# A change to a kernel

A Trainium2 kernel in raw Bass. Each change is traced through the code before it is run; then its result is given, and at the end why.

## The inputs

From the reference program:

~~~python
D_MODEL = 1024
BATCH = 1
SEQ = 512
DEPTH = 2
GRID_W = 64
NA_HEADS = 4
NA_HEAD_DIM = 64
NA_KH = 8
NA_KW = 16
NA_QB = 16
MLA_HEADS = 4
MLA_Q_LORA = 256
MLA_KV_LORA = 128
MLA_NOPE = 64
MLA_ROPE = 32
MLA_V = 64
GQA_HEADS = 8
GQA_KV_HEADS = 2
GQA_HEAD_DIM = 64
N_BRANCHES = 3
FFN_HIDDEN = -(-8 * D_MODEL // (3 * 256)) * 256
Q_BLOCK = 128
ROPE_THETA = 10000.0
AXIAL_THETA = 10000.0
NORM_EPS = 1e-6
N_MOD = 6
DEPTH_2 = 1
CHUNK = 64
EPS = 1e-6
D_A = D_MODEL
CONV_A = 3
D_B = D_MODEL
LRU_HEADS = 16
LRU_BW = D_B // LRU_HEADS
CONV_B = 4
LRU_C = 8.0
D_C = D_MODEL
RWKV_HEAD = 64
RWKV_HEADS = D_C // RWKV_HEAD
R_W = 64
R_A = 64
R_V = 32
R_G = 128
LNX_EPS = RWKV_HEAD * 1e-5
D_FF = 4 * D_MODEL
N_BRANCH = 3
COLS_A = 3 * D_A
COLS_B = 2 * D_B
COLS_GATE = N_BRANCH * D_MODEL
COLS_C = 3 * D_C + R_W + R_A + R_G
N_IN = COLS_A + COLS_B + COLS_GATE + COLS_C
_drawn_inputs = setup_inputs
def setup_inputs(seed=0):
    out = dict(first_inputs(seed))
    for name, value in second_inputs(seed + 1).items():
        if name != "x":
            out[name + "_2"] = value
    return out
def setup_inputs(seed=0):
    import zlib
    import numpy as np
    out = dict(_drawn_inputs(seed))
    spreads = {}
    factors = {'norm_mix_g': 5.019,
     'na_rpb': 4.078,
     'mla_q_norm_g': 8.0,
     'mla_kv_norm_g': 7.279,
     'gqa_q_norm_g': 8.0,
     'gqa_k_norm_g': 8.0,
     'merge_b_2': 8.0,
     'lru_conv_b_2': 8.0,
     'lru_ba_2': 172.362,
     'lru_bi_2': 64.0,
     'rwkv_w2_2': 8.0,
     'rwkv_a0_2': 5.005,
     'rwkv_a2_2': 4.858,
     'rwkv_lnx_g_2': 4.56,
     'rwkv_lnx_b_2': 33.58}
    for name, (base, spread) in spreads.items():
        noise = np.random.default_rng([zlib.crc32(name.encode()), seed]).standard_normal(out[name].shape)
        drawn = base * np.exp(spread * noise) if base else spread * noise
        out[name] = __import__('jax').numpy.asarray(drawn.astype(out[name].dtype))
    for name, factor in factors.items():
        out[name] = (out[name] * factor).astype(out[name].dtype)
    return out
~~~

## The kernel

This version passes the check below. Parts that the changes do not touch are left out, as marked.

~~~python
from contextlib import ExitStack, contextmanager
import numpy as np
import concourse.bass as bass
from concourse import mybir
ALU = mybir.AluOpType
ACT = mybir.ActivationFunctionType
AX_X = mybir.AxisListType.X
F32 = mybir.dt.float32
F32R = mybir.dt.float32r
P = 128
S = 512
D = 1024
KD = D // P
DEPTH = 2
GRID = 64
BIAS_ROWS = 4 * 15 * 127
# ... lines 17 to 20 left out
RING = 4
T_IN, T_MLA, T_MERGE, T_OUT, T_GU, T_DOWN = 0, 16, 20, 20 + 4 * KD, 20 + 5 * KD, 20 + 5 * KD + 2 * KF
T_LAYER = T_DOWN + 3 * KD
T_B2 = DEPTH * T_LAYER
# ... lines 25 to 27 left out
T_USED = T_MLP + 64
T_TOTAL = -(-T_USED // RING) * RING
# ... lines 30 to 35 stand in the diff
    def slot(tile, col=0, cols=1024):
        slots.append((tile, col, cols))
    def add(kind, n, steps, last=True):
# ... lines 39 to 63 left out
    branch("mla", 1, 2, 2)
    for m in range(2, KD):
        gate("gb", 1, m)
        branch("mla", m, 2, 2)
    return prods, slots
PRODS, SLOTS = att_products()
PIDX = {(kind, n): p for p, (kind, n, _, _, _) in enumerate(PRODS)}
GATES = [(k, n) for k, n, *_ in PRODS if k in ("ga", "gb", "gc")]
GATE_OF = {"na": "ga", "gqa": "gc", "mla": "gb"}
# ... lines 73 to 78 stand in the diff
        for n, count in enumerate(fills(s)):
            at += [(s, n == 0)] * count
    out = [[] for _ in range(STEPS_ATT)]
    done = 0
    for p in range(FIRST, len(PRODS)):
        done += PRODS[p][2]
        if done <= len(at):
            s, early = at[done - 1]
# ... lines 87 to 92 left out
NORMS = {14: 0, 8: 1, 10: 2, 6: 3, 7: 4, 11: 5, 12: 6, 13: 7}
COMPACT = {10: (0, 2), 6: (8, 1), 7: (8, 1), 11: (12, 2), 12: (20, 2), 13: (28, 2)}
# ... lines 95 to 102 stand in the diff
G_GU, G_DOWN = G_OUT + KD, G_OUT + KD + 2 * KF
G_LAYER = G_DOWN + 3 * KD
G_B2 = DEPTH * G_LAYER + G_MORE
def mix_products():
    at = {kind: n for n, kind in enumerate(("xb", "k", "v", "r", "small", "ca", "gb", "g0", "xa", "ba", "g1", "g2"))}
    prods, slots = [], [(T_B2, 0, 1024), (T_B2 + 1, 0, 1024)]
    def full(kind, m):
        slots.append((T_B2 + 2 + T_M * m + at[kind], 0, 1024))
# ... lines 111 to 113 left out
        for kind in kinds:
# ... lines 115 to 120 left out
        for kind in ("xb", "ca", "gb", "g0"):
            full(kind, m)
        small(("wa", "wi"), m, 256)
        for kind in ("xa", "ba", "g1", "g2"):
# ... lines 125 to 145 left out
N_ADA = DEPTH * NMOD * KD
N_FIRST = 2 * KD
def modulation():
    due, after, starts, done = {}, [], {}, 0
# ... lines 150 to 164 left out
        after[n] = max(after[n], after[n - 1])
# ... lines 166 to 169 left out
RAW = [("tile", k_) for k_ in range(KD)]
# ... lines 171 to 195 left out
W_X = 34
# ... lines 197 to 202 left out
ACC, SC, PT, OB, SUM = 0, 2, 4, 6, 7
PAIR = SC
K_FACTOR, K_ROOT, KK, A_KK, DECAY, Y = 2, 3, 4, 5, 5, 6
SH_M, SC_M, G_M, SH_F, SC_F, G_F = (KD * i for i in range(NMOD))
V_MIX, V_FFN, V_CQ, V_CKV, V_GQ, V_GK, V_LAYER = 0, 8, 16, 18, 19, 20, 21
HALF_SWAP = list(range(16, 32)) + list(range(16))
class Count:
# ... lines 210 to 215 left out
    def at(self, var, coef):
# ... lines 217 to 228 left out
class Steps:
    def __init__(self, eng, sem, per_loop, passed):
        self.passed = passed
        self.eng, self.sem, self.at, self.per_loop = eng, sem, Count(0), per_loop
    def __call__(self, ins):
        ins.then_inc(self.sem, 1)
        self.at = self.at + 1
    def sync(self):
        self.eng.wait_ge(self.sem, self.at.value())
    @contextmanager
    def loop(self, name, n, start=0):
        per = self.per_loop.get(name, 0)
        self.eng.sem_inc(self.passed, 1)
        with self.eng.Fori(start, n) as i:
            before = self.at
# ... lines 244 to 246 left out
            made = self.at.const - base
            assert made == per, (name, made)
        self.at = before + (n - start) * per
# ... lines 250 to 252 left out
def three_passes(mm, out, w_hi, w_lo, r_hi, r_lo, first, last):
    mm(out, w_hi, r_hi, start=first, stop=False)
    mm(out, w_hi, r_lo, start=False, stop=False)
# ... lines 256 to 262 stand in the diff
        def sem(name):
            return ctx.enter_context(nc.semaphore(name))
        ps = ctx.enter_context(nc.psum_tensor("ps", [P, 8, S], F32))
        ident = sb("ident", [P, P])
        ones = sb("ones", [P, P])
        epsb = sb("epsb", [P, 6])
        vecx = sb("vecx", [P, W_X])
# ... lines 270 to 283 left out
        blk = sb("blk", [P, P])
        rt, rs, tmp, hf = (work[:, i, :] for i in range(4))
        region = ExitStack()
        with region:
            mod = sb("mod", [P, DEPTH * NMOD * KD], into=region)
# ... lines 289 to 296 stand in the diff
            with ExitStack() as r:
                oT = sb("oT", [P, 2, 8, S], F32R, into=r)
                with ExitStack() as r2:
                    pj = sb("pj", [P, 17, S], into=r2)
                    vt = sb("vt", [P, 3, 4, P], into=r2)
# ... lines 302 to 314 stand in the diff
                    mg = sb("mg", [P, 2, KD, S], F32R, into=r2)
# ... lines 316 to 321 stand in the diff
                first_mod = sb("first_mod", [P, KD, 2, D], into=r)
        passed = sem("passed")
        with ExitStack() as r:
# ... lines 325 to 327 left out
            with ExitStack() as r2:
                xaR = sb("xaR", [P, 2, S], F32R, into=r2)
                xgR = sb("xgR", [P, 2, S], F32R, into=r2)
# ... lines 331 to 342 left out
                sp = sb("sp", [P, 8, KD], into=r2)
# ... lines 344 to 361 left out
        s_x, s_vec, s_in = sem("s_x"), sem("s_vec"), sem("s_in")
        s_mod = [sem(f"s_mod{k}") for k in range(KD)]
        first_done = sem("first_done")
# ... lines 365 to 373 stand in the diff
        tile_used = sem("tile_used")
        ada_used = sem("ada_used")
# ... lines 376 to 384 left out
        vt_turned, vt_copied = sem("vt_turned"), sem("vt_copied")
        p_turned, p_copied = sem("p_turned"), sem("p_copied")
        rope_ready, mla_ready = sem("rope_ready"), sem("mla_ready")
        scores_ready, max_ready, probs_ready = sem("scores_ready"), sem("max_ready"), sem("probs_ready")
        exp_done, pv_done, ot_used = sem("exp_done"), sem("pv_done"), sem("ot_used")
# ... lines 390 to 411 left out
        def _(sp):
            sp.dma_start(cs[:], c.broadcast_to([P, D])).then_inc(s_c, 16)
            sp.dma_start(xT[:], x).then_inc(s_x, 16)
            def load(r):
                what, n = RAW[r]
                if r >= RING:
                    before, number = RAW[r - RING]
                    sp.wait_ge(ada_used if before == "mod" else tile_ready, number + 1)
                tile, col, cols = (n, 0, 1024) if what == "mod" else ring_source(n)
                if what == "tile" and n < KD:
                    at = N_ADA + tile
                    source = weights[at:at + 3, :, col:col + 2 * P].rearrange("m p n -> p m n")
                    sp.dma_start(raw[:, r % RING, 0:cols].rearrange("p (m n) -> p m n", m=3), source).then_inc(raw_ready[r % RING], 16)
                    return
                source = weights[tile if what == "mod" else N_ADA + tile, :, col:col + cols]
                sp.dma_start(raw[:, r % RING, 0:cols], source).then_inc(raw_ready[r % RING], 16)
            for k in range(KD):
                if k % 2 == 0:
                    load(k)
# ... lines 431 to 439 stand in the diff
                load(r)
            for k in range(0, KD, 2):
                sp.wait_ge(fin_ready, k + 2)
                sp.dma_start(out[:, k:k + 2, :], xT[:, k:k + 2, :]).then_inc(s_out, 16)
            sp.wait_ge(s_out, 16 * (KD // 2))
        @block.gpsimd
        def _(pool):
            for g in range(G_USED):
# ... lines 448 to 454 left out
                for first in range(0, cols, S):
                    part = slice(first, min(first + S, cols))
                    ins = nc.gpsimd.tensor_tensor(wR[:, u, 1, part], raw[:, r % RING, part], wR[:, u, 0, part], ALU.subtract)
                ins.then_inc(tile_ready, 1)
        @block.scalar
        def _(act):
            A = nc.scalar.activation
            done = Steps(act, act_done, {}, passed)
            for dst, src in ((adab, ada_b), (vl, vec1)):
                act.dma_start(dst[:], src).then_inc(s_vec, 16)
            act.wait_ge(s_pad, 1)
            act.dma_start(rows[:, 48:79], rpb).then_inc(s_rows, 16)
# ... lines 467 to 481 stand in the diff
                A(sq[:, q.mod(2), :], src, ACT.Square).then_inc(sq_ready, 1)
            def root(q, r, width, eps=0):
                act.wait_ge(sq_used, (q + (1 + C_UNIT)).value())
                act.wait_ge(root_used, (r + 1).value())
                A(rt, ps[:, SUM, :], ACT.Sqrt, bias=epsb[:, eps:eps + 1], scale=1.0 / width).then_inc(root_ready, 1)
            logs = []
            def inverse_root(q, r, width, eps=0):
                act.wait_ge(sq_used, (q + (1 + C_UNIT)).value())
                A(rt, ps[:, SUM, :], ACT.Ln, bias=epsb[:, eps:eps + 1], scale=1.0 / width).then_inc(log_ready, 1)
# ... lines 491 to 493 left out
                A(rs, rt, ACT.Exp, scale=-0.5).then_inc(root_ready, 1)
            def first_hi(g):
# ... lines 496 to 499 left out
                A(wR[:, u, 0, 0:cols], raw[:, r % RING, 0:cols], ACT.Copy).then_inc(hi_done, 1)
            def round_h(H, shift, with_bias=False):
# ... lines 502 to 504 left out
                for k in range(KD):
# ... lines 506 to 510 left out
                    A(hR[:, 0, k, :], full, ACT.Identity, bias=lm[:, shift + k:shift + k + 1]).then_inc(h_rounded, 1)
                    if with_bias and k == 2:
                        act.wait_ge(s_rows, 16)
                        act.dma_start(dram_bias.ap(), rows[:]).then_inc(s_rows, 16)
                    elif with_bias and k == 3:
# ... lines 516 to 522 stand in the diff
            def norm(q, r, p, first=False):
                for k in range(KD):
# ... lines 525 to 528 left out
                    if first and k in (1, 3):
# ... lines 530 to 533 left out
            for l in range(DEPTH):
                Q, R, PR, TI = 24 * l, R_LAYER * l, P_LAYER * l, G_LAYER * l + G_MORE
                norm(Count(Q), Count(R), Count(PR - KD), l == 0)
                round_h(2 * KD * l, SH_M, l == 0)
                def ended(p):
# ... lines 539 to 541 left out
                    elif l == 0 and p < FIRST:
                        act.wait_ge(tile_used, KD - 1 + p // 3)
                    elif last:
                        act.wait_ge(tile_used, TI + slot + 1)
# ... lines 546 to 556 stand in the diff
                    src, freed = ps[:, bank, :], bank_free[(PR + p) % 2]
                    if kind in GATE_OF:
                        return
                    ended(p)
                    if kind == "in":
                        if n in NORMS:
# ... lines 563 to 569 stand in the diff
                        A(pj[0:64, 4 + n, :], ps[0:64, bank, :], ACT.Copy).then_inc(freed, 1)
                    elif kind == "v":
                        A(pj[:, (8, 16)[n], :], src, ACT.Copy).then_inc(freed, 1)
                    else:
# ... lines 574 to 577 left out
                        A(sg[:, j % 2, :], src, ACT.Tanh, scale=0.5).then_inc(freed, 1)
                def roots(t):
# ... lines 580 to 585 left out
                    if t == 7:
                        A(rt[:, 0:8], ps[:, SUM, 0:8], ACT.Sqrt, bias=epsb[:, 0:1], scale=1.0 / 64)
                        A(rt[:, 8:12], ps[:, SUM, 8:12], ACT.Sqrt, bias=epsb[:, 0:1], scale=1.0 / 256).then_inc(root_ready, 1)
                    else:
                        A(rt[:, 12:36], ps[:, SUM, 12:36], ACT.Sqrt, bias=epsb[:, 0:1], scale=1.0 / 64).then_inc(root_ready, 1)
                for p in range(FIRST):
                    evacuate(p)
# ... lines 593 to 619 stand in the diff
                        turn(j)
                    for p, _ in ENDS[s]:
                        evacuate(p)
                    if s > 0:
                        for p, _ in ENDS[s - 1]:
# ... lines 625 to 630 left out
                def gate_tanh(i, j, bank):
                    act.wait_ge(act_ready, Count(j - 2 + C_UNIT + 1 + KF * l).at(i, 2).value())
                    act.wait_ge(tile_used, Count(TI + G_GU + 2 * j + 1).at(i, 4).value())
# ... lines 634 to 798 left out
        def _(pe):
# ... lines 800 to 887 left out
            for l in range(DEPTH):
                Q, R, PR, TI = 24 * l, R_LAYER * l, P_LAYER * l, G_LAYER * l + G_MORE
# ... lines 890 to 898 left out
                def dense(first, end):
                    for p in range(first, end):
                        kind, n, _, slot, last = PRODS[p]
# ... lines 902 to 916 left out
                        elif kind == "k":
                            slot_, bank = need_tile(Count(t)), claim(Count(PR + p))
                            col = 64 * (n % 2)
                            three_passes(MM, ps[0:64, bank, :], weight(slot_, 0, col, 64), weight(slot_, 1, col, 64),
                                         oT[:, 0, 7, :], oT[:, 1, 7, :], True, True).then_inc(signal, 1)
                            yield
                        elif kind == "v":
                            slot_, bank = need_tile(Count(t)), claim(Count(PR + p))
                            three_passes(MM, ps[:, bank, :], weight(slot_, 0, n * P), weight(slot_, 1, n * P),
# ... lines 926 to 942 stand in the diff
                    pe.wait_ge(root_ready, R + ROOT_OF[t])
                    pe.wait_ge(sq_ready, (q + 1).value())
                    src = sq[:, q.mod(2), :]
                    if t not in COMPACT:
                        MM(ps[:, SUM, :], (blk if t == 14 else ones)[:], src, start=True, stop=True).then_inc(sq_used, 1)
# ... lines 948 to 959 left out
                def scores(s):
                    b = s % 4
                    if s == NA:
                        evacuated(pe, Count(PR + 4))
                        evacuated(pe, Count(PR + 5))
                    elif GQA <= s < MLA and b == 0:
                        pe.wait_ge(rope_ready, 5 * l + (s - GQA) // 4 + 2)
                    elif s >= MLA and b == 0:
# ... lines 968 to 978 stand in the diff
                            q, k = pj[0:96, head, b * P:(b + 1) * P], pj[0:96, 4 + head, :]
                        pe.wait_ge(probs_ready, u - 1) if u > 1 else None
# ... lines 981 to 999 stand in the diff
                                    start=(kb == 0), stop=(kb == 3))
                    mm.then_inc(pv_done, 1)
                work_left = dense(2 if l else FIRST, P_OUT)
                def fill(n):
                    for _ in range(n):
                        next(work_left, None)
                if l:
                    pair_of_products((TI, TI + 1), H)
                    for p in range(2, FIRST):
                        fill(8)
                        if p < 4:
# ... lines 1011 to 1028 stand in the diff
                    for j in TURN_AT.get(s, ()):
                        turn(j)
                    fill(f2)
                    fill(f3)
                turn_probs(STEPS_ATT - 1)
                fill(3)
                times_v(STEPS_ATT - 1)
# ... lines 1036 to 1080 left out
            def mix_dense():
                for p, (kind, m, _, slot, last) in enumerate(MIX):
                    t, signal = G_B2 + slot, tile_used if last else part_ready
                    if kind in ("w", "a", "g", "wa", "wi"):
                        lo_, hi_, col, src = {"w": (0, 64, 0, xaR), "a": (64, P, 0, xaR), "g": (0, P, 1, xgR),
# ... lines 1086 to 1118 left out
            def block_of(left, right, bank, col, cc, half, h, at_half):
                at = cc * P + 64 * half
# ... lines 1121 to 1135 left out
            def pair(bank, col, cc, h, left, right, half, at_half):
# ... lines 1137 to 1330 left out
        def _(dve):
# ... lines 1332 to 1341 left out
            for j, e in enumerate((EPS, 0.0, LNX_EPS, EPS * EPS)):
                ins = V.memset(epsb[:, j:j + 1], e)
# ... lines 1344 to 1352 left out
            def modulate(first, n):
                for j in range(first, first + n):
# ... lines 1355 to 1357 left out
                    V.tensor_tensor_reduce(raw[:, r % RING, :], raw[:, r % RING, :], cs[:], 1.0, 0.0, ALU.mult, ALU.add,
                                           accum_out=mod[:, j:j + 1]).then_inc(ada_used, 1)
# ... lines 1360 to 1397 left out
            def add_square(q, k, last=KD - 2):
# ... lines 1399 to 1401 left out
                elif k > 1:
                    ins = V.tensor_tensor(tmp, sq[:, (q + k).mod(2), :], tmp, ALU.add)
# ... lines 1404 to 1408 left out
            def first_rows(k):
                dve.wait_ge(s_mod[k], 32)
                dve.sem_inc(passed, 1)
                for j, row in enumerate((SH_M + k, SC_M + k)):
                    V.tensor_tensor_reduce(first_mod[:, k, j, :], first_mod[:, k, j, :], cs[:], 1.0, 0.0, ALU.mult, ALU.add,
                                           accum_out=mod[:, row:row + 1]).then_inc(ada_used, 1)
                dve.wait_ge(ada_used, 2 * k + 2)
                both = slice(SH_M + k, SC_M + k + 1, SC_M - SH_M)
# ... lines 1417 to 1421 left out
            def first_tile(k):
                V.scalar_tensor_tensor((tmp, hf)[k % 2], xT[:, k, :], gs[:, 0, k:k + 1], rs, ALU.mult, ALU.mult
                                       ).then_inc(full_ready, 1)
                if k == KD - 1:
                    dve.wait_ge(full_ready, KD)
                    dve.sem_inc(root_used, 1)
            def first_low(k):
                dve.wait_ge(h_rounded, k + 1)
                V.scalar_tensor_tensor(hR[:, 1, k, :], (tmp, hf)[k % 2], lm[:, SH_M + k:SH_M + k + 1], hR[:, 0, k, :],
                                       ALU.add, ALU.subtract).then_inc(h_ready, 1)
# ... lines 1432 to 1438 left out
            for k in range(1, KD):
                if k > 1:
                    first_rows(k)
                first_tile(k)
# ... lines 1443 to 1449 stand in the diff
            for l in range(DEPTH):
                Q, R, PR, TI = 24 * l, R_LAYER * l, P_LAYER * l, G_LAYER * l + G_MORE
# ... lines 1452 to 1457 stand in the diff
                    take_modulation(l, 0, N_FIRST)
                    take_gain(0, SC_M, V_MIX)
# ... lines 1460 to 1468 stand in the diff
                    dve.wait_ge(tile_used, TI + PRODS[p][3] + 1)
                def post(p):
# ... lines 1471 to 1475 left out
                    if kind == "na":
# ... lines 1477 to 1515 left out
                def q_root(r, at, end, factors):
                    dve.wait_ge(root_ready, R + r + 1)
                    V.reciprocal(rq[:, at:end], rt[:, at:end]).then_inc(root_used, 1)
                    dve.wait_ge(root_used, R + r + 2)
                    for a, b, factor in factors:
                        v(V.tensor_scalar(rq[:, a:b], rq[:, a:b], factor, None, ALU.mult))
                    v.sync()
                def kr_rope():
                    evacuated(dve, Count(PR + PIDX["in", 9]))
                    dve.sem_inc(passed, 1)
                    v(V.stream_shuffle(hf[64:96, :], pj[64:96, 9, :], HALF_SWAP))
                    v.sync()
# ... lines 1528 to 1534 stand in the diff
                    v.sync()
                def q_rope(h):
                    evacuated(dve, Count(PR + PIDX["q", h]))
                    q1 = pj[64:96, h, :]
                    dve.sem_inc(passed, 1)
# ... lines 1540 to 1544 left out
                    ins = V.tensor_tensor(q1, q1, hf[64:96, :], ALU.add)
                    if h % 2:
                        ins.then_inc(mla_ready, 1)
# ... lines 1548 to 1566 left out
                def behind(s):
                    if s == 2:
                        rope(14)
                    elif s == 3:
                        latent(8, 7)
                    elif s == 4:
                        latent(6, 2)
                    elif s == 5:
                        latent(7, 3)
                    elif s == 6:
                        kr_rope()
# ... lines 1578 to 1591 stand in the diff
                            v.sync()
# ... lines 1593 to 1600 stand in the diff
                        V.tensor_scalar(prob[:, h, :], ps[:, SC + h, :], rinv[:, h:h + 1], None, ALU.mult).then_inc(probs_ready, 1)
                def outputs(s):
# ... lines 1603 to 1621 stand in the diff
                    behind(s)
                    if l == 0:
# ... lines 1624 to 1627 left out
                outputs(STEPS_ATT - 1)
# ... lines 1629 to 1686 left out
            TT, TS, STT = V.tensor_tensor, V.tensor_scalar, V.scalar_tensor_tensor
# ... lines 1688 to 1731 left out
            def masked(m, what, dst, src, mask, signal=True):
                dve.wait_ge(mat_ready, len(RW) * m + RW.index(what) + 1)
                ins = TT(dst, src, mask, ALU.mult)
# ... lines 1735 to 1744 left out
            def whole_mask(m, what, n):
                src = ps[:, 5:7, :].rearrange("p h (a n) -> p (h a) n", n=P)
# ... lines 1747 to 2104 left out
    half = np.arange(P) // 64
# ... lines 2106 to 2126 left out
    vecx = np.concatenate([columns(v) for v in (a["norm1_g_2"][0], a["norm2_g_2"][0], a["final_g_2"], mu[3 * D:], a["final_norm_g"])], 1)
# ... lines 2128 to 2143 left out
~~~

## The check

Each version is built for the chip and then run in the instruction-level simulator with its race detector on. The run must end, and the outputs must be finite and agree with the reference within bounds. A version can fail by a data race, a semaphore race, a deadlock, NaN or inf, wrong values, a read of memory that it has not written, or a refusal by the build. The simulator fills memory that was never written with NaN and refuses most reads of bytes that still belong to an earlier tile.

## Change 1, to the kernel above

~~~diff
--- before.py
+++ after.py
@@ -30,6 +30,13 @@
 FILL_IN = (14, 8, 10, 15, 6, 7, 9, 11, 12, 13)
 IN_ORDER = (4, 5, 0, 1, 2, 3) + FILL_IN
 NA, GQA, MLA, STEPS_ATT = 0, 8, 24, 32
+ATT = 28
+NA_COLS = 16
+BAND = 32
+BAND_AT = (0, 8, 24, 32)
+BAND_KIND = (0, 1, 1, 2)
+BAND_TABLE = (16, 8, 0)
+NA_WIDE = 48
 FIRST = 6
 def att_products():
     prods, slots = [], []
@@ -73,6 +80,10 @@
 BRANCH_OF = {g: b for b, g in GATE_OF.items()}
 def fills(s):
     return (4, 3, 3) if s < GQA else (3, 2, 1) if s < MLA - 1 else (2, 1, 1) if s < MLA else (5, 3, 4)
+def active(s):
+    return s >= GQA or s % 2 == 0
+def att(s):
+    return s - 4 if s >= GQA else s // 2
 def ends():
     out, at = [], []
     for s in range(STEPS_ATT):
@@ -95,8 +106,11 @@
 ROOT_OF = {14: 1, 8: 2, 10: 3, 6: 3, 7: 3, 11: 4, 12: 4, 13: 4}
 ROOT_LAST = {14, 8, 7, 13}
 R_LAYER = 6
-TURNS = ((0, 0, 4), (1, 1, 5), (2, 2, 15), (3, 0, 8), (4, 1, 16))
-TURN_AT = {4: (2,), 20: (3, 4)}
+TURNS = ((4, 0), (4, 1), (5, 0), (5, 1), (15, 0), (8, 0), (16, 0))
+N_TURNS = len(TURNS)
+TURN_AT = {1: (2, 3), 4: (4,), 20: (5, 6)}
+TURN_FREE = {2: 2, 3: 2, 4: 4, 5: 32, 6: 32}
+TURNED_BY = {0: 2, 2: 4, 4: 4, 8: 5, 24: 7}
 PARTS = sum(not last for *_, last in PRODS)
 G_MORE = KD - FIRST
 G_OUT = len(SLOTS)
@@ -256,7 +270,7 @@
     return mm(out, w_lo, r_hi, start=False, stop=last)
 def build(nc, x, c, weights, ada_b, vec1, rpb, vec2_in, vecx_in, tables1, out):
     dram_bias = nc.dram_tensor("bias_rows", (DEPTH * 4 * 15, 127), F32, kind="Internal")
-    dram_copies = nc.dram_tensor("bias_copies", (DEPTH, GRID, BIAS_ROWS), F32, kind="Internal")
+    dram_copies = nc.dram_tensor("bias_copies", (DEPTH, NA_COLS, BIAS_ROWS), F32, kind="Internal")
     with ExitStack() as ctx:
         def sb(name, shape, dt=F32, into=None):
             return (into or ctx).enter_context(nc.sbuf_tensor(name, shape, dt))
@@ -289,8 +303,8 @@
             adab = sb("adab", [P, DEPTH * NMOD * KD], into=region)
             vl = sb("vl", [P, DEPTH * V_LAYER], into=region)
             lvec = sb("lv", [P, V_LAYER], into=region)
-            colmask = sb("colmask", [P, GRID], into=region)
-            sb("to_block1", [P, 56], into=region)
+            colmask = sb("colmask", [P, 3, BAND], into=region)
+            sb("to_block1", [P, 24], into=region)
             tab = sb("tab", [P, 2, S], into=region)
             tabm = sb("tabm", [P, 2, S], into=region)
             cs = sb("cs", [P, D], into=region)
@@ -302,13 +316,14 @@
                     pT = sb("pT", [P, 2, 4, P], into=r2)
                     prob = sb("prob", [P, 2, S], into=r2)
                     sg = sq
-                    nmax = sb("nmax", [P, 2], into=r2)
-                    top = sb("top", [P, 2], into=r2)
-                    rsum = sb("rsum", [P, 2], into=r2)
-                    rinv = sb("rinv", [P, 2], into=r2)
+                    nmax = sb("nmax", [P, 4], into=r2)
+                    top = sb("top", [P, 4], into=r2)
+                    rsum = sb("rsum", [P, 4], into=r2)
+                    rinv = sb("rinv", [P, 4], into=r2)
                     rq = sb("rq", [P, 36], into=r2)
                     with ExitStack() as r3:
-                        bias = sb("bias", [P, 4, 14, GRID], into=r3)
+                        bias = sb("bias", [P, 4, 3, 8 * BAND], into=r3)
+                        vna = sb("vna", [P, 8, P], into=r3)
                     with ExitStack() as r3:
                         mgacc = sb("mgacc", [P, KD, S], into=r3)
                 with ExitStack() as r2:
@@ -316,6 +331,9 @@
             with ExitStack() as r:
                 act_f = sb("act_f", [P, 2, KF, S], F32R, into=r)
                 tg = sb("tg", [P, 2, S], into=r)
+            with ExitStack() as r:
+                sb("to_gqa_out", [P, 4, S], into=r)
+                rpb_wide = sb("rpb_wide", [P, 4, 8, NA_WIDE], into=r)
             with ExitStack() as r:
                 rows = sb("rows", [DEPTH * 60, 127], into=r)
                 ctanh = sb("ctanh", [P, D], into=r)
@@ -365,9 +383,10 @@
         m_full, m_rounded = sem("m_full"), sem("m_rounded")
         k_taken, v_taken = sem("k_taken"), sem("v_taken")
         s_tab = sem("s_tab")
+        s_mask = sem("s_mask")
         s_rows = sem("s_rows")
         s_pad = sem("s_pad")
-        s_bias = [sem(f"s_bias{i}") for i in range(2)]
+        s_bias = sem("s_bias")
         raw_ready = [sem(f"raw_ready{i}") for i in range(RING)]
         hi_done = sem("hi_done")
         tile_ready = sem("tile_ready")
@@ -431,9 +450,12 @@
                     load(k + 1)
                 for j, row in enumerate((SH_M + k, SC_M + k)):
                     sp.dma_start(first_mod[:, k, j, :], weights[row]).then_inc(s_mod[k], 16)
-            for dst, src in ((vecx, vecx_in), (colmask, tables1["colmask"]), (ident, tables1["ident"]),
-                             (blk, tables1["blk"])):
+            for dst, src in ((vecx, vecx_in), (ident, tables1["ident"]), (blk, tables1["blk"])):
                 sp.dma_start(dst[:], src).then_inc(s_in, 16)
+            for kind, n in ((0, 0), (1, 1), (2, 3)):
+                for row in range(8):
+                    sp.dma_start(colmask[16 * row:16 * row + 16, kind, :],
+                                 tables1["colmask"][16 * n:16 * n + 16, BAND_AT[n]:BAND_AT[n] + BAND]).then_inc(s_mask, 16)
             for dst, src in ((tab, tables1["axial"]), (tabm, tables1["rope"])):
                 sp.dma_start(dst[:], src).then_inc(s_tab, 16)
             for r in range(KD, len(RAW)):
@@ -467,15 +489,15 @@
             act.wait_ge(s_c, 16)
             A(ctanh[:], cs[:], ACT.Tanh, scale=0.5).then_inc(cs_tanh, 1)
             def copy_rows(l):
-                act.dma_start(bass.AP(dram_copies, GRID * BIAS_ROWS * l, [[BIAS_ROWS, GRID], [1, BIAS_ROWS]]),
-                              bass.AP(dram_bias, BIAS_ROWS * l, [[0, GRID], [1, BIAS_ROWS]])).then_inc(s_rows, 16)
-            def load_bias(l, heads):
+                act.dma_start(bass.AP(dram_copies, NA_COLS * BIAS_ROWS * l, [[BIAS_ROWS, NA_COLS], [1, BIAS_ROWS]]),
+                              bass.AP(dram_bias, BIAS_ROWS * l, [[0, NA_COLS], [1, BIAS_ROWS]])).then_inc(s_rows, 16)
+            def load_bias(l, first_row, end):
                 act.wait_ge(s_rows, 32 + 16 * (l + 1))
-                for h in heads:
-                    for half in range(2):
-                        first = GRID * BIAS_ROWS * l + (h * 15 + 1 - half) * 127 + GRID - 1
-                        act.dma_start(bias[64 * half:64 * half + 64, h],
-                                      bass.AP(dram_copies, first, [[BIAS_ROWS - 1, GRID], [127, 14], [1, GRID]])).then_inc(s_bias[h // 2], 16)
+                for row in range(first_row, end):
+                    for h in range(4):
+                        first = NA_COLS * BIAS_ROWS * l + (h * 15 + 7 - row) * 127 + GRID - 1 - NA_COLS
+                        act.dma_start(rpb_wide[16 * row:16 * row + 16, h],
+                                      bass.AP(dram_copies, first, [[BIAS_ROWS - 1, NA_COLS], [127, 8], [1, NA_WIDE]])).then_inc(s_bias, 16)
             act.wait_ge(s_x, 16)
             def square(src, q):
                 act.wait_ge(sq_used, (q + (1 - 2 + C_UNIT)).value())
@@ -516,7 +538,7 @@
                         act.wait_ge(s_rows, 32)
                         copy_rows(0)
                     elif with_bias and k >= 6:
-                        load_bias(0, (2 * k - 12, 2 * k - 11))
+                        load_bias(0, 4 * k - 24, 4 * k - 20)
                 act.preload_act_table_set("exp_and_others")
             def log_and_exp():
                 act.preload_act_table_set("natural_log_exp_and_others")
@@ -546,11 +568,12 @@
                     else:
                         act.wait_ge(part_ready, PARTS * l + sum(not x[4] for x in PRODS[:p + 1]))
                 def turn(j):
-                    _, tile, _ = TURNS[j]
-                    act.wait_ge(vt_turned, 5 * l + j + 1)
-                    if 32 * l + 8 * (j // 3) > 0:
-                        act.wait_ge(pv_done, 32 * l + 8 * (j // 3))
-                    A(vt[:, tile].rearrange("p a n -> p (a n)"), ps[:, PT + j % 2, :], ACT.Copy).then_inc(vt_copied, 1)
+                    dst = (vt[:, 0], vt[:, 1], vna[:, 0:4], vna[:, 4:8], vt[:, 2], vt[:, 0], vt[:, 1])[j]
+                    act.wait_ge(vt_turned, N_TURNS * l + j + 1)
+                    before = ATT * l + (att(GQA) if j >= 5 else 0)
+                    if before > 0:
+                        act.wait_ge(pv_done, before)
+                    A(dst.rearrange("p a n -> p (a n)"), ps[:, PT + j % 2, :], ACT.Copy).then_inc(vt_copied, 1)
                 def evacuate(p):
                     kind, n = PRODS[p][:2]
                     bank = FIRST_BANKS[p] if l == 0 and p < FIRST else PAIR + p if p < 2 else ACC + (PR + p) % 2
@@ -563,7 +586,12 @@
                             square(src, Count(Q + KD + NORMS[n]))
                         gain = {10: V_GQ, 11: V_GQ, 12: V_GQ, 13: V_GQ, 6: V_CQ, 7: V_CQ + 1}.get(n)
                         scale = 0.125 if n in (0, 1) else 1.0 if gain is None else lvec[:, gain:gain + 1]
-                        A(pj[:, n, :], src, ACT.Copy, scale=scale).then_inc(freed, 1)
+                        dst = pj[:, n, :]
+                        if n < 2:
+                            dst, src = dst.rearrange("p (n r c) -> p r n c", n=4, r=8), src.rearrange("p (r n c) -> p r n c", n=4, r=8)
+                        elif n < 6:
+                            dst, src = dst.rearrange("p (c r) -> p r c", r=8), src.rearrange("p (r c) -> p r c", r=8)
+                        A(dst, src, ACT.Copy, scale=scale).then_inc(freed, 1)
                     elif kind == "q":
                         A(pj[0:96, n, :], ps[0:96, bank, :], ACT.Copy).then_inc(freed, 1)
                     elif kind == "k":
@@ -593,27 +621,31 @@
                     if p in (2, 3) and l:
                         turn(p - 2)
                     if p in (1, 2) and l:
-                        load_bias(l, (2 * p - 2, 2 * p - 1))
+                        load_bias(l, 4 * p - 4, 4 * p)
                 if l == 0:
                     turn(0)
                     turn(1)
                     copy_rows(1)
                 for s in range(STEPS_ATT + 1):
-                    U = 64 * l + 2 * s
-                    if s > 0:
+                    if s > 0 and active(s - 1):
                         for h in range(2):
-                            u = U - 2 + h
-                            act.wait_ge(p_turned, u + 1)
-                            act.wait_ge(pv_done, 32 * l + s - 1) if l + s > 1 else None
+                            before = ATT * l + att(s - 1)
+                            act.wait_ge(p_turned, 2 * before + h + 1)
+                            act.wait_ge(pv_done, before) if before else None
                             A(pT[:, h].rearrange("p a n -> p (a n)"), ps[:, PT + h, :], ACT.Copy).then_inc(p_copied, 1)
                     if s == STEPS_ATT:
                         break
-                    for h in range(2):
-                        u = U + h
+                    for h in range(2 if active(s) else 0):
+                        u = 2 * (ATT * l + att(s)) + h
                         act.wait_ge(max_ready, u + 1)
+                        if s < GQA:
+                            for i in range(2):
+                                part, c = ps[:, SC + h, 256 * i:256 * i + 256], slice(2 * h + i, 2 * h + i + 1)
+                                ins = A(part, part, ACT.Exp, bias=nmax[:, c], accum_out=rsum[:, c])
+                            ins.then_inc(exp_done, 1)
+                            continue
                         b = s % 4
-                        scale = (1.0 if s < GQA else
-                                 rq[:, (0, 12, 20, 28)[(s - GQA) // 4] + 2 * b + h:][:, 0:1] if s < MLA else rq[:, 8 + b:9 + b])
+                        scale = rq[:, (0, 12, 20, 28)[(s - GQA) // 4] + 2 * b + h:][:, 0:1] if s < MLA else rq[:, 8 + b:9 + b]
                         A(ps[:, SC + h, :], ps[:, SC + h, :], ACT.Exp, bias=nmax[:, h:h + 1], scale=scale,
                           accum_out=rsum[:, h:h + 1]).then_inc(exp_done, 1)
                     for j in TURN_AT.get(s, ()):
@@ -926,17 +958,18 @@
                                          oT[:, 0, 7, :], oT[:, 1, 7, :], True, True).then_inc(signal, 1)
                             yield
                         else:
-                            pe.wait_ge(ot_used, 32 * l + {"na": GQA, "gqa": MLA, "mla": STEPS_ATT}[kind])
+                            pe.wait_ge(ot_used, ATT * l + {"na": att(GQA), "gqa": att(MLA), "mla": ATT}[kind])
                             ks = {"na": (0, 1), "gqa": (4, 5, 6, 7), "mla": (2, 3)}[kind]
                             yield from steps_of(t, PR + p, ks, o_hi, o_lo, signal)
                 def turn(j):
-                    _, _, tile = TURNS[j]
+                    tile, half = TURNS[j]
                     evacuated(pe, Count(PR + {4: 0, 5: 1, 15: PIDX["in", 15], 8: PIDX["v", 0], 16: PIDX["v", 1]}[tile]))
-                    before = 64 * l + {0: 0, 1: 0, 2: 8, 3: 40, 4: 40}[j]
+                    before = 2 * ATT * l + TURN_FREE.get(j, 0)
                     if before:
                         pe.wait_ge(p_copied, before)
                     for b in range(4):
-                        mm = nc.tensor.transpose(ps[:, PT + j % 2, b * P:(b + 1) * P], pj[:, tile, b * P:(b + 1) * P], ident[:])
+                        at = 8 * BAND_AT[2 * half + b // 2] + P * (b % 2) if j < 4 else b * P
+                        mm = nc.tensor.transpose(ps[:, PT + j % 2, b * P:(b + 1) * P], pj[:, tile, at:at + P], ident[:])
                     mm.then_inc(vt_turned, 1)
                 def sum_tile(t):
                     q = Count(Q + KD + NORMS[t])
@@ -968,11 +1001,19 @@
                         pe.wait_ge(mla_ready, 2 * l + (s - MLA) // 4 + 1)
                         for h in range(4):
                             evacuated(pe, Count(PR + PIDX["k", h]))
-                    for h in range(2):
-                        u, rows = 64 * l + 2 * s + h, slice(64 * h, 64 * h + 64)
-                        if s < GQA:
-                            q, k = pj[rows, s // 4, b * P:(b + 1) * P], pj[rows, 2 + s // 4, :]
-                        elif s < MLA:
+                    for i in range(2 if s < GQA else 0):
+                        n = s % 4 + i
+                        for h in range(2):
+                            u, rows = 2 * (ATT * l + att(s)) + h, slice(64 * h, 64 * h + 64)
+                            q = pj[rows, s // 4, n * P:(n + 1) * P]
+                            k = pj[rows, 2 + s // 4, 8 * BAND_AT[n]:8 * BAND_AT[n] + 8 * BAND]
+                            pe.wait_ge(probs_ready, u - 1) if u > 1 and i == 0 else None
+                            mm = MM(ps[:, SC + h, 256 * i:256 * i + 256], q, k, start=True, stop=True)
+                            if i:
+                                mm.then_inc(scores_ready, 1)
+                    for h in range(2 if s >= GQA else 0):
+                        u, rows = 2 * (ATT * l + att(s)) + h, slice(64 * h, 64 * h + 64)
+                        if s < MLA:
                             q, k = pj[rows, 10 + (s - GQA) // 4, b * P:(b + 1) * P], pj[rows, 14, :]
                         else:
                             head = 2 * ((s - MLA) // 4) + h
@@ -981,19 +1022,29 @@
                         MM(ps[:, SC + h, :], q, k, start=True, stop=True).then_inc(scores_ready, 1)
                 def turn_probs(s):
                     for h in range(2):
-                        u = 64 * l + 2 * s + h
+                        u = 2 * (ATT * l + att(s)) + h
                         pe.wait_ge(probs_ready, u + 1)
                         pe.wait_ge(p_copied, u - 1) if u > 1 else None
-                        if s in (0, 4, 20) or s == 1:
-                            pe.wait_ge(vt_copied, 5 * l + {0: 2, 1: 2, 4: 3, 20: 5}[s])
+                        if s in TURNED_BY:
+                            pe.wait_ge(vt_copied, N_TURNS * l + TURNED_BY[s])
                         for kb in range(4):
                             mm = nc.tensor.transpose(ps[:, PT + h, kb * P:(kb + 1) * P], prob[:, h, kb * P:(kb + 1) * P], ident[:])
                         mm.then_inc(p_turned, 1)
                 def times_v(s):
-                    if 32 * l + s:
-                        pe.wait_ge(ot_used, 32 * l + s)
-                    pe.wait_ge(p_copied, 64 * l + 2 * s + 2)
-                    tile = s // 4 if s < GQA else 2 if s < MLA else (s - MLA) // 4
+                    before = ATT * l + att(s)
+                    if before:
+                        pe.wait_ge(ot_used, before)
+                    pe.wait_ge(p_copied, 2 * before + 2)
+                    if s < GQA:
+                        v_of = vna[:, :, :] if s // 4 else vt[:, 0:2].rearrange("p t a n -> p (t a) n")
+                        for i in range(2):
+                            for kb in range(2):
+                                for h in range(2):
+                                    mm = MM(ps[64 * h:64 * h + 64, OB, i * P:i * P + P], v_of[:, 2 * (s % 4 + i) + kb, 64 * h:64 * h + 64],
+                                            pT[:, h, 2 * i + kb, :], start=(kb == 0), stop=(kb == 1))
+                        mm.then_inc(pv_done, 1)
+                        return
+                    tile = 2 if s < MLA else (s - MLA) // 4
                     for kb in range(4):
                         for h in range(2):
                             mm = MM(ps[64 * h:64 * h + 64, OB, 0:P], vt[:, tile, kb, 64 * h:64 * h + 64], pT[:, h, kb, :],
@@ -1011,18 +1062,20 @@
                             turn(p - 2)
                 else:
                     first_products()
-                    pe.wait_ge(s_in, 16 * 4)
+                    pe.wait_ge(s_in, 16 * 3)
                     for j in range(2):
                         evacuated(pe, Count(FIRST_BANKS.index(PT + j)))
                         turn(j)
                 for s in range(STEPS_ATT):
                     f1, f2, f3 = fills(s)
-                    scores(s)
-                    if s:
+                    if active(s):
+                        scores(s)
+                    if s and active(s - 1):
                         turn_probs(s - 1)
                     fill(f1)
+                    if s and active(s - 1):
+                        times_v(s - 1)
                     if s:
-                        times_v(s - 1)
                         for p, _ in ENDS[s - 1]:
                             if PRODS[p][0] == "in" and PRODS[p][1] in NORMS:
                                 sum_tile(PRODS[p][1])
@@ -1443,7 +1496,7 @@
                 first_low(k - 1)
             first_low(KD - 1)
             rows_done = N_FIRST
-            dve.wait_ge(s_in, 16 * 4)
+            dve.wait_ge(s_in, 16 * 3)
             v(V.tensor_tensor(f1sq[:], vecx[:, X_F1:X_F1 + KD], vecx[:, X_F1:X_F1 + KD], ALU.mult))
             v.sync()
             v(V.tensor_scalar(f1sq[:], f1sq[:], EPS, None, ALU.add))
@@ -1452,6 +1505,7 @@
                 H = 2 * KD * l
                 if l == 0:
                     dve.wait_ge(s_tab, 32)
+                    dve.wait_ge(s_mask, 16 * 24)
                 else:
                     v(V.tensor_copy(lvec[:], vl[:, l * V_LAYER:(l + 1) * V_LAYER]))
                     v.sync()
@@ -1460,9 +1514,13 @@
                     take_root(Count(R))
                     norm(H, 0, SH_M)
                 def mask_bias(pair):
-                    dve.wait_ge(s_bias[pair], 64 * l + 64)
-                    bv = bias[:, 2 * pair:2 * pair + 2].rearrange("p h j n -> p (h j) n")
-                    v(V.tensor_tensor(bv, bv, colmask[:].unsqueeze(1).broadcast_to([P, 28, GRID]), ALU.add))
+                    dve.wait_ge(s_bias, 512 * l + 512)
+                    wide = rpb_wide[:, 2 * pair:2 * pair + 2].rearrange("p h k e -> p (h k) e")
+                    for kind, first in enumerate(BAND_TABLE):
+                        for h in range(2):
+                            v(V.tensor_tensor(bias[:, 2 * pair + h, kind].rearrange("p (j k) -> p j k", k=8),
+                                              wide[:, 8 * h:8 * h + 8, first:first + BAND].rearrange("p k j -> p j k"),
+                                              colmask[:, kind].unsqueeze(2).broadcast_to([P, BAND, 8]), ALU.add))
                     v.sync()
                 mask_bias(0)
                 def ended(p):
@@ -1528,7 +1586,7 @@
                     v(V.tensor_tensor(hf[64:96, :], hf[64:96, :], tabm[64:96, 1, :], ALU.mult))
                     v(V.tensor_tensor(pj[64:96, 9, :], pj[64:96, 9, :], tabm[64:96, 0, :], ALU.mult))
                     v.sync()
-                    dve.wait_ge(vt_turned, 5 * l + 2)
+                    dve.wait_ge(vt_turned, N_TURNS * l + 4)
                     dve.wait_ge(lat_ready, 3 * l + 3)
                     for h in range(4):
                         v(V.tensor_tensor(pj[64:96, 4 + h, :], pj[64:96, 9, :], hf[64:96, :], ALU.add))
@@ -1578,14 +1636,17 @@
                 def maxima(s):
                     b = s % 4
                     for h in range(2):
-                        u, src = 64 * l + 2 * s + h, ps[:, SC + h, :]
+                        u, src = 2 * (ATT * l + att(s)) + h, ps[:, SC + h, :]
                         dve.wait_ge(scores_ready, u + 1)
                         if s < GQA:
-                            bb = bias[:, 2 * (s // 4) + h, 6 - 2 * b:14 - 2 * b, :].rearrange("p j n -> p (j n)")
-                            dve.sem_inc(passed, 1)
-                            v(V.tensor_tensor_reduce(src, src, bb, 1.0, -3e38, ALU.add, ALU.max, accum_out=top[:, h:h + 1]))
+                            both = slice(2 * h, 2 * h + 2)
+                            for i in range(2):
+                                part = src[:, 256 * i:256 * i + 256]
+                                dve.sem_inc(passed, 1)
+                                v(V.tensor_tensor_reduce(part, part, bias[:, 2 * (s // 4) + h, BAND_KIND[s % 4 + i]], 1.0, -3e38,
+                                                         ALU.add, ALU.max, accum_out=top[:, 2 * h + i:2 * h + i + 1]))
                             v.sync()
-                            V.tensor_scalar(nmax[:, h:h + 1], top[:, h:h + 1], -1.0, None, ALU.mult).then_inc(max_ready, 1)
+                            V.tensor_scalar(nmax[:, both], top[:, both], -1.0, None, ALU.mult).then_inc(max_ready, 1)
                         else:
                             scale = (rq[:, (0, 12, 20, 28)[(s - GQA) // 4] + 2 * b + h:][:, 0:1] if s < MLA else rq[:, 8 + b:9 + b])
                             v(V.tensor_reduce(top[:, h:h + 1], src, AX_X, ALU.max, negate=True))
@@ -1593,8 +1654,16 @@
                             V.tensor_scalar(nmax[:, h:h + 1], top[:, h:h + 1], scale, None, ALU.mult).then_inc(max_ready, 1)
                 def weights_of(s):
                     for h in range(2):
-                        u = 64 * l + 2 * s + h
+                        u = 2 * (ATT * l + att(s)) + h
                         dve.wait_ge(exp_done, u + 1)
+                        if s < GQA:
+                            both = slice(2 * h, 2 * h + 2)
+                            v(V.reciprocal(rinv[:, both], rsum[:, both]))
+                            v.sync()
+                            dve.wait_ge(p_turned, u - 1) if u > 1 else None
+                            V.tensor_tensor(prob[:, h].rearrange("p (i k) -> p i k", i=2), ps[:, SC + h, :].rearrange("p (i k) -> p i k", i=2),
+                                            rinv[:, both].unsqueeze(2).broadcast_to([P, 2, 256]), ALU.mult).then_inc(probs_ready, 1)
+                            continue
                         v(V.reciprocal(rinv[:, h:h + 1], rsum[:, h:h + 1]))
                         v.sync()
                         dve.wait_ge(p_turned, u - 1) if u > 1 else None
@@ -1603,19 +1672,27 @@
                     tile = s // 4 if s < GQA else 4 + (s - GQA) // 4 if s < MLA else 2 + (s - MLA) // 4
                     if s == GQA + 12:
                         ended(PIDX["v", 1])
-                    dve.wait_ge(pv_done, 32 * l + s + 1)
+                    dve.wait_ge(pv_done, ATT * l + att(s) + 1)
                     hi, lo = (oT[:, part, tile, (s % 4) * P:(s % 4 + 1) * P] for part in (0, 1))
-                    v(V.tensor_copy(hi, ps[:, OB, 0:P]))
+                    src = ps[:, OB, 0:P]
+                    if s < GQA:
+                        at = NA_COLS * (s % 4)
+                        hi, lo = (oT[:, part, tile, :].rearrange("p (r c) -> p r c", c=GRID)[:, :, at:at + 2 * NA_COLS]
+                                  .rearrange("p r (i c) -> p i r c", i=2) for part in (0, 1))
+                        src = ps[:, OB, 0:2 * P].rearrange("p (i r c) -> p i r c", i=2, r=8)
+                    v(V.tensor_copy(hi, src))
                     v.sync()
-                    V.tensor_tensor(lo, ps[:, OB, 0:P], hi, ALU.subtract).then_inc(ot_used, 1)
+                    V.tensor_tensor(lo, src, hi, ALU.subtract).then_inc(ot_used, 1)
                 for s in range(STEPS_ATT):
-                    maxima(s)
+                    if active(s):
+                        maxima(s)
                     for p, early in ENDS[s]:
                         if early and PRODS[p][0] in GATE_OF:
                             post(p)
                     between(s)
-                    weights_of(s)
-                    if s:
+                    if active(s):
+                        weights_of(s)
+                    if s and active(s - 1):
                         outputs(s - 1)
                     if s == 1:
                         mask_bias(1)
~~~

### Trace

1. The diff, in order.
 - Constants: `ATT = 28`, 16-column query blocks, 32-column key bands. `active(s)` and `att(s)` drop odd NA steps.
 - `TURNS` has seven entries. `TURN_AT`, `TURN_FREE` and `TURNED_BY` govern `vt_turned`, `vt_copied` and banks PT, PT+1 (4, 5).
 - `dram_copies` has 16 copies; `colmask` is [P,3,32]; statistics have 4 columns; `bias` is [P,4,3,256]; `vna` and `rpb_wide` are new.
 - New `s_mask`, single `s_bias`; `s_in` waits fall to 48.
 - ACT: `load_bias`, `turn`, permuted evacuation, two Exps per head in NA.
 - PE: `turn`, `scores`, `turn_probs`, `times_v` and the main loop.
 - DVE: `mask_bias`, `maxima`, `weights_of`, `outputs`.

2. Do the step numbers close? Active NA steps 0, 2, 4, 6 give att 0..3. Step 8 gives 4, step 24 gives 20, step 31 gives 27, and the total is 28. The output-product waits use 4, 20 and 28. Closed.

3. Do the bands cover the windows? Block 0 needs columns 0..22 and band 0..31 has them. Block 1 needs 8..38 against 8..39. Block 2 needs 24..54 against 24..55. Block 3 needs 40..63 against 32..63. K is stored column by column with 8 rows, so `8 * BAND_AT[n]` starts 256 contiguous keys. V is turned from the same two 128-key pieces per block. Queries are stored `(n r c)`, which matches partition 16*row+c. Closed.

4. Bias table: the DRAM start is (15h+7-row)*127+47, and partition c subtracts c. The least offset is 47-15 = 32, not negative. Index 63+k-q needs e = 16+j, 8+j, 0+j for relative starts 0, -8, -16, which is `BAND_TABLE = (16, 8, 0)`; 16+32 = 48 fills `NA_WIDE`. The largest reach, 59*127+94 = 7587, is under 7620. Closed.

5. DMA counts: 3*8 = 24 mask loads against `16 * 24`. Bias loads are 8*4 = 32, so 512 per layer, against `512 * l + 512`. Both wait for the full count, so sharing the semaphore hides nothing. `s_in` has three loads against 48. Closed.

6. Space and overlap: `bias` is 12288 bytes and `vna` 4096, together 16384, equal to `mgacc`. `rpb_wide` covers bytes 8192..14335 of the region. That is part 0, tiles 4 to 6 of `oT`; tile 7, which holds the latent, begins at 14336. `mask_bias(1)` runs at step 1, before the GQA outputs. The other overlay's full extent rests partly on omitted lines.

7. PSUM groups in `times_v`: for each i, kb=0 starts and kb=1 stops, with the heads in separate quadrants. The i=1 start clears the bits of a finished i=0 group only; data stays, as the Trainium skill's PSUM page states. The score halves are single start-and-stop products. The new two-input DVE calls that read PSUM read it through one tensor input and SBUF through the other, with at most three free dimensions. Closed.

8. Banks PT and PT+1, first trips. `turn(0)` and `turn(1)` fill them, and ACT raises `vt_copied` to 2. `turn_probs(0)` waits for 2. At step 1 `turn(2)` and `turn(3)` wait `p_copied` >= 2, so both probability copies are out. `turn_probs(2)`, issued at step 3, waits `vt_copied` >= 4. Closed for these.

9. Middle trip, layer 0. `TURN_AT[4] = (4,)`. PE at step 4 waits `p_copied` >= 4 and transposes tile 15 into `PT + 4 % 2`, bank 4. ACT at step 4 issues the Exps of step 4 and only then copies this bank to `vt[:, 2]`, raising `vt_copied` from 4 to 5. At step 5 there is no `scores(5)`, and `turn_probs(4)` has h=0, u = 4. It waits `probs_ready` >= 5, `p_copied` >= 3 and, by `TURNED_BY[4]`, `vt_copied` >= 4. Then it writes bank 4. Does any of these imply the fifth copy?
 - `vt_copied` >= 4 was met by `turn(3)`.
 - `p_copied` >= 3 comes from step 2's probabilities, before `turn(4)`.
 - `probs_ready` >= 5 comes from `weights_of(4)`, which waits `exp_done` >= 5. That Exp stands before the tile copy in ACT's queue, so its completion says nothing about the copy.

10. Could a fill between them order it? FILL_IN has ten products. If each is eight pieces, as `fill(8)` per product suggests, they take 80 pieces, the eight NA steps of ten. Step 4 covers pieces 40..49. Product 11 ends at piece 47, and product 12 claims a bank at 48. That bank needs product 10, which ended at piece 39, and ACT evacuated it in step 3. ACT evacuates product 11 after the tile copy, but product 13, which needs it, is claimed at piece 56, in step 5 after `turn_probs(4)`. The fills supply no edge. The body of `between` is left out, so an indirect edge through it cannot be excluded from print. The printed DVE calls that follow the statistics, `outputs` and `behind(4)`, come after `weights_of(4)`.

11. The old code put `4: 3` in the same wait, where 3 was the count including the turn issued at step 4. The new count including it is 5, yet entry 4 has 4; the 5 is asked for only at step 8. So the guard for `vt[:, 2]` as data is present, and the guard for the PSUM bank is gone.

12. The late trip has the same shape. At step 20 `turn(5)` uses bank 5 and `turn(6)` bank 4, after `p_copied` >= 32. `turn_probs(20)`, issued at step 21, has u = 32 and 33. It waits `p_copied` >= 31 and 32, `probs_ready` >= 33 and 34, and no `vt_copied`, since 20 is missing from `TURNED_BY`. `scores(21)` asks `probs_ready` 33 and 34, which again follow Exps placed before both copies. The old table had `20: 5`. Some shorter fill product could give an edge here; step 9 does not depend on that.

13. Is a PE write beside the ACT read harmful? The Trainium skill's PSUM page says two engines on one bank and quadrant at once raise a collision and return wrong data, and that such accesses need a semaphore guard. Here the same bytes are read by ACT and overwritten by PE. Engine queues do not order one another.

14. Remaining places: `vna` is rewritten in layer 1 only after `pv_done` 28. `vt[:, 0]` and `vt[:, 1]` are rewritten for MLA after `pv_done` 28l+4. `kr_rope` waits `vt_turned` 7l+4, covering all four reads of tiles 4 and 5. Closed.

15. Ranking: geometry, counts and space hold. The first fault forecast is the unordered pair on PSUM bank 4 in layer 0, ACT's copy of `turn(4)` against the PE transposes of `turn_probs(4)`; the pair at step 20 follows. The forecast is a report from the race detector.

Verdict before the run: it fails with a data race (chance of passing: 10 in 100).

### Result

The version failed with a data race.

~~~text
PsumBankConflict: PSUM bank conflict (core 0): PE WRITE(ps) and the earlier Activation READ(ps) both use PSUM bank 4, partitions 0-31, and nothing orders them: the earlier instruction is Activation instruction #103 and engine PE is only synchronized with Activation instructions through #100.
Prior Instruction I-4130 : ACT Activation wait:S[vt_turned]>=5 out=[dt.float32@vt_set+1024:[[1536, 128], [1, 512]]] in=[dt.float32@ps_set+2048:[[4096, 128], [1, 512]], 0, 1, 0] func=ActivationFunctionType.Copy  update:S[vt_copied]++1
Current Instruction I-6705 :  PE Matmult wait:S[vt_copied]>=4 out=[dt.float32@ps_set+2048:[[4096, 128], [1, 128]]] in=[dt.float32@ident_set:[[128, 128], [1, 128]], dt.float32@prob_set:[[1024, 128], [1, 128]]] start_tensor_calc=True stop_tensor_calc=True is_transpose=True tile_size=(128, 128) tile_position=(0, 0) 
~~~

## Trying a fix

Step 9 found this fault: Activation #103, I-4130, is the `turn(4)` copy at `vt_turned` >= 5; PE's I-6705 waits only `vt_copied` >= 4 before writing bank 4. `TURNED_BY[4]` must be 5; step 12's twin needs a new entry, `20: 7`, which makes 8 and 24 redundant.

~~~diff
--- before.py
+++ after.py
@@ -111,5 +111,5 @@
 TURN_AT = {1: (2, 3), 4: (4,), 20: (5, 6)}
 TURN_FREE = {2: 2, 3: 2, 4: 4, 5: 32, 6: 32}
-TURNED_BY = {0: 2, 2: 4, 4: 4, 8: 5, 24: 7}
+TURNED_BY = {0: 2, 2: 4, 4: 5, 20: 7}
 PARTS = sum(not last for *_, last in PRODS)
 G_MORE = KD - FIRST
~~~

Each wait now counts every tile copy out of banks 4 and 5 before the next probabilities overwrite them, in both layers. ACT issues those copies in steps 4 and 20, needing only PE transposes already queued and old `pv_done` counts, so no cycle appears. The tile data at steps 8 and 24 stays guarded, since PE has waited earlier. No space total moves. The main risk is a second fault in the new overlays or access patterns, hidden until now. Chance of passing: 77 in 100.

The patched version passed the check.

The run confirms that the build ends, passes the race detector and agrees with the reference; the patched version was not run on a chip. The patch cures the fault. Only one line differs: the count for step 4 rises from 4 to 5, the entry `20: 7` is added, and the entries for 8 and 24 are dropped. The 16-column geometry stays whole. PE gives up the freedom to start `turn_probs(4)` or `turn_probs(20)` before ACT's tile copies. The entry `20: 7` was not tested alone, and the printed code shows no further place to mend.

## Why change 1 failed

The deciding rule is in the Trainium skill's PSUM page: two engines on one bank and quadrant need a semaphore between them. The original kernel protected the same places with `4: 3` and `20: 5`, its counts including the turns just issued. A chip would be harmed, by a collision error and wrong data, or by V overwritten before it is copied, if the accesses met (not run).

The trace in hindsight. The forecast was right. Steps 9 and 11 decided it and hold: the first found the unordered pair, the second the slip against the old `4: 3`. Step 10 rested on an assumed eight pieces per product and on the omitted body of `between`; the result settles that neither gave an edge for the pair at step 4. The pair of step 12, at kernel step 20, is not in the message and was not run to. The patched version does not have it, because `20: 7` waits for both copies. Step 6 left the overlay's extent partly to omitted lines; the pass of the patched version settles that for the simulator only.

To carry over. When a change renumbers copies that pass through PSUM banks shared with another producer, check that the next writer of each bank is ordered after the latest copy out, by a wait for the count that includes it or through another wait, and not only that the reader of the copied data is. Do this at every step where such a copy is issued.
